# A change to a kernel

A Trainium2 kernel in raw Bass. Each change is traced through the code before it is run; then its result is given, and at the end why.

## The inputs

From the reference program:

~~~python
D_MODEL = 1024
BATCH = 1
SEQ = 1024
DEPTH = 1
N_META = 16
CHUNK = 128
Q_BLOCK = 128
PAD = CHUNK - N_META
D_SSD = 2 * D_MODEL
SSD_HEAD_DIM = 64
H_SSD = D_SSD // SSD_HEAD_DIM
SSD_GROUPS = 4
D_STATE = 128
CONV_K = 4
CONV_DIM = D_SSD + 2 * SSD_GROUPS * D_STATE
H_ATT = 16
ATT_HEAD_DIM = 64
D_ATT = H_ATT * ATT_HEAD_DIM
N_COLS = D_SSD + CONV_DIM + H_SSD + D_ATT + 3 * D_ATT + H_ATT + 2 * D_MODEL
EPS = 1e-6
PLE_DIM = 256
HEAD_DIM = 64
DIFF_HEADS = 4
DIFF_QK = 2 * HEAD_DIM
DIFF_V = 2 * HEAD_DIM
DIFF_WIDTH = DIFF_HEADS * DIFF_V
DIL_HEADS = 8
DIL_WIDTH = DIL_HEADS * HEAD_DIM
DIL_PATTERNS = ((128, 1), (512, 4), (2048, 16))
MIX_WIDTH = DIFF_WIDTH + DIL_WIDTH
NORM_EPS = 1e-6
MASK_VALUE = -1e30
IN_SPLIT_SIZES = (
    DIFF_HEADS * DIFF_QK,
    DIFF_HEADS * DIFF_QK,
    DIFF_WIDTH,
    DIL_WIDTH,
    DIL_WIDTH,
    DIL_WIDTH,
    MIX_WIDTH,
)
IN_WIDTH = sum(IN_SPLIT_SIZES)
_drawn_inputs = setup_inputs
def setup_inputs(seed=0):
    out = dict(first_inputs(seed))
    for name, value in second_inputs(seed + 1).items():
        if name != "x":
            out[name + "_2"] = value
    return out
def setup_inputs(seed=0):
    import zlib
    import numpy as np
    out = dict(_drawn_inputs(seed))
    spreads = {}
    factors = {'mix_norm_g_2': 6.635,
     'diff_q_norm_g_2': 8.0,
     'diff_k_norm_g_2': 8.0,
     'lambda_q1_2': 6.07,
     'lambda_k1_2': 4.399,
     'lambda_k2_2': 3.909,
     'diff_sub_norm_g_2': 8.0,
     'dil_q_norm_g_2': 8.0,
     'dil_k_norm_g_2': 8.0,
     'ple_norm_g_2': 8.0}
    for name, (base, spread) in spreads.items():
        noise = np.random.default_rng([zlib.crc32(name.encode()), seed]).standard_normal(out[name].shape)
        drawn = base * np.exp(spread * noise) if base else spread * noise
        out[name] = __import__('jax').numpy.asarray(drawn.astype(out[name].dtype))
    for name, factor in factors.items():
        out[name] = (out[name] * factor).astype(out[name].dtype)
    return out
~~~

## The kernel

This version passes the check below. Parts that the changes do not touch are left out, as marked.

~~~python
import concourse.bass as bass
from concourse import mybir
from contextlib import ExitStack
import math
F32 = mybir.dt.float32
F32R = mybir.dt.float32r
BF16 = mybir.dt.bfloat16
ALU = mybir.AluOpType
ACT = mybir.ActivationFunctionType
P = 128
D = 1024
T = 1024
META = 16
L = META + T
KT = D // P
CH = T // P
GROUPS, HG = 4, 8
SSD_H, ATT_H = 32, 16
# ... lines 19 to 22 left out
EARLY = 4
HALVES = [(META, META + 512), (META + 512, L)]
# ... lines 25 to 55 left out
def gemm_k(nc, out, w_hi, w_lo, a_hi, a_lo, k, kk=KT, first=True, final=True):
    nc.tensor.matmul(out, w_hi[:, k], a_hi, start=(k == 0 and first), stop=False)
    nc.tensor.matmul(out, w_hi[:, k], a_lo, start=False, stop=False)
    return nc.tensor.matmul(out, w_lo[:, k], a_hi, start=False, stop=(k == kk - 1 and final))
def gemm(nc, out, w_hi, w_lo, a_hi, a_lo, kk=KT):
    for k in range(kk):
        last = gemm_k(nc, out, w_hi, w_lo, a_hi(k), a_lo(k), k, kk)
# ... lines 63 to 66 left out
class Weights:
    def __init__(self, nc, ctx, src):
        self.nc, self.src, self.base = nc, src, -2
        self.raw = ctx.enter_context(nc.sbuf_tensor("w_raw", [P, 2, KT, P], F32))
        self.hi = ctx.enter_context(nc.sbuf_tensor("w_hi", [P, 2, KT, P], F32R))
        self.lo = ctx.enter_context(nc.sbuf_tensor("w_lo", [P, 2, KT, P], F32R))
# ... lines 73 to 82 left out
    def load(self, eng, i, per, n, row=None):
        m = i * per + (self.base + n + 2)
        eng.wait_ge(self.raw_free, m + 1)
        src = self.src[bass.ds(m if row is None else row, 1)].rearrange("a p k -> (a p) k")
        eng.dma_start(self.raw[:, n % 2].rearrange("p k n -> p (k n)"), src).then_inc(self.loaded[n % 2], 16)
    def split(self, eng, i, per, n):
# ... lines 89 to 93 left out
        self.nc.gpsimd.tensor_scalar(self.hi[:, r], self.raw[:, r], 1.0, 1.0, ALU.mult, ALU.mult).then_inc(self.hi_done, 1)
        eng.wait_ge(self.hi_done, m + 1)
        self.nc.gpsimd.tensor_tensor(self.lo[:, r], self.raw[:, r], self.hi[:, r].bitcast(F32),
# ... lines 97 to 99 left out
    def wait(self, eng, i, per, n):
        eng.wait_ge(self.ready, i * per + (self.base + n + 1))
# ... lines 102 to 104 left out
def lead_phase(nc, K, xT, gain, u_hi, u_lo):
    NCH = CH + 1
    with ExitStack() as ctx:
# ... lines 108 to 114 left out
        turned, copied, squared, rooted, inverted, diag_ok, spread, scaled, hi_ok, lo_ok = (s(n) for n in
            ["turned", "copied", "squared", "rooted", "inverted", "diag", "spread", "scaled", "hi", "lo"])
        block = ctx.enter_context(nc.Block())
        ps = K.psum
# ... lines 119 to 125 left out
        def _(sp):
# ... lines 127 to 131 left out
            for dst, src in consts[2:]:
                sp.dma_start(dst[:, :], src).then_inc(late_in, 16)
# ... lines 134 to 140 left out
        def _(pe):
# ... lines 142 to 146 left out
            def first_projection(j, chunks):
                K.W.wait(pe, 0, 0, 2)
                pe.wait_ge(lo_ok, chunks)
                a, b = THIRDS[j]
                gemm(nc, ps[:, 512 * (6 + j):512 * (6 + j) + b - a], K.W.hi[:, 0], K.W.lo[:, 0],
                     lambda k: u_hi[:, k, a:b], lambda k: u_lo[:, k, a:b])
# ... lines 153 to 169 left out
        def _(act):
            def high(c):
                act.wait_ge(scaled, c + 1)
                nc.scalar.activation(u_hi[:, :, cols_of(c)], un[:, c % 2, :, 0:size(c)], ACT.Copy).then_inc(hi_ok, 1)
# ... lines 174 to 187 left out
        def _(dve):
            def low(c):
                dve.wait_ge(hi_ok, c + 1)
                nc.vector.tensor_tensor(u_lo[:, :, cols_of(c)], un[:, c % 2, :, 0:size(c)], u_hi[:, :, cols_of(c)].bitcast(F32),
# ... lines 192 to 221 left out
def ssd_phase(nc, K, u_hi, u_lo, sm):
    NCH, NP = CH + 1, 6 * 3
    with ExitStack() as ctx:
        sb = lambda n, sh, dt=F32: ctx.enter_context(nc.sbuf_tensor(n, sh, dt))
        W = K.W
# ... lines 227 to 271 left out
        ps = K.psum
# ... lines 273 to 327 left out
        def _(pe):
            def project(g, t):
                W.wait(pe, g, 10, t)
                for j, (a, b) in enumerate(THIRDS):
# ... lines 332 to 338 left out
                    gemm(nc, bank(3 * (t % 2) + j, b - a), W.hi[:, t % 2], W.lo[:, t % 2],
                         lambda k: u_hi[:, k, a:b], lambda k: u_lo[:, k, a:b]).then_inc(proj_ok, 1)
            def early_gate(i):
                W.wait(pe, GROUPS - 1, 10, 10 + i)
                for h, (a, b) in enumerate(HALVES):
                    gemm(nc, bank(2 * i + h), W.hi[:, i % 2], W.lo[:, i % 2],
                         lambda k: u_hi[:, k, a:b], lambda k: u_lo[:, k, a:b]).then_inc(fill_mm, 1)
            def project_rows():
                pe.wait_ge(w_split, 1)
                for j, (a, b) in enumerate(THIRDS):
                    gemm(nc, ps[0:SM, 512 * (3 + j):512 * (3 + j) + b - a], whi, wlo,
                         lambda k: u_hi[:, k, a:b], lambda k: u_lo[:, k, a:b]).then_inc(rows_mm, 1)
# ... lines 351 to 371 left out
            def one(g, more):
# ... lines 373 to 402 left out
                def zunit(u):
                    t, h = 6 + u // 2, u % 2
                    if h == 0:
                        W.wait(pe, g, 10, t)
# ... lines 407 to 410 left out
                    a, b = HALVES[h]
                    gemm(nc, bank(0), W.hi[:, t % 2], W.lo[:, t % 2],
                         lambda k: u_hi[:, k, a:b], lambda k: u_lo[:, k, a:b]).then_inc(zproj, 1)
# ... lines 414 to 470 left out
        def _(act):
# ... lines 472 to 474 left out
            def load_sums(g, d):
                src = sums_src[g:g + 1, d - 1] if isinstance(g, int) else sums_src[bass.ds(g, 1), d - 1]
                act.dma_start(sums[:, d % 2], src.to_broadcast([P, HG, P])).then_inc(sums_in[d % 2], 16)
            def take(g, t):
                act.wait_ge(conv_ok, g * 6 + t + 1)
                for j, (a, b) in enumerate(THIRDS):
# ... lines 481 to 483 left out
                    src = bank(6 + j if (g, t) == (0, 0) and j < 2 else 3 * (t % 2) + j, b - a)
                    nc.scalar.activation(raw[:, t % 2, 3 + a:3 + b], src, ACT.Copy).then_inc(raw_ok, 1)
# ... lines 486 to 755 left out
def ssd_out_phase(nc, K, u_hi, u_lo, res, late):
    NY = 16
    with ExitStack() as ctx:
        sb = lambda n, sh, dt=F32: ctx.enter_context(nc.sbuf_tensor(n, sh, dt))
        W = K.W
# ... lines 761 to 764 left out
        hi_ok, lo_ok, done, copied, stored = s("hi"), s("lo"), s("done"), s("copied"), K.pssd_st
        gate_mm, gate_ok, gate_st = s("gate_mm"), s("gate_copied"), s("gate_stored")
        gate_bank = lambda i, h: ps[:, 2048 + 1024 * i + 512 * h:2048 + 1024 * i + 512 * h + 512]
        block = ctx.enter_context(nc.Block())
        ps = K.psum
# ... lines 770 to 785 left out
        def _(pe):
            W.wait(pe, 0, NY, -1)
            for h, (a, b) in enumerate(HALVES):
                gemm(nc, gate_bank(1, h), W.hi[:, 1], W.lo[:, 1], lambda k: u_hi[:, k, a:b], lambda k: u_lo[:, k, a:b]).then_inc(gate_mm, 1)
            for h in range(2):
                for f in range(8):
                    pe.wait_ge(copied, h * 8 + f + 1)
                    for p in range(2):
                        W.wait(pe, h, NY, 2 * f + p)
                        for k in range(KT):
                            if f == 0:
                                pe.wait_ge(lo_ok, h * NY + 8 * p + k + 1)
                            last = gemm_k(nc, ps[:, 512 * (f % 4):512 * (f % 4 + 1)], W.hi[:, p], W.lo[:, p],
# ... lines 799 to 801 left out
        def _(act):
# ... lines 803 to 820 left out
            def late_gate(i):
                for j in range(2):
# ... lines 823 to 826 left out
                    nc.scalar.activation(late[:, i, 512 * j:512 * j + 512], gate_bank(i, j), ACT.Copy).then_inc(gate_ok, 1)
# ... lines 828 to 847 left out
            for k in range(8, NY):
                split(1, k)
            for f in range(8):
                release(16 + 2 * f)
                finish(1, f)
        @block.vector
        def _(dve):
            for k in range(2 * NY):
                dve.wait_ge(hi_ok, k + 1)
                nc.vector.tensor_tensor(y_lo[:, k % NY], yraw[:, k % NY], y_hi[:, k % NY].bitcast(F32), ALU.subtract).then_inc(lo_ok, 1)
def pieces_of(n):
    return [(a, min(a + 512, n)) for a in range(0, n, 512)]
def run_passes(eng, n, one):
    with eng.Fori(0, n // 2 - 1) as i:
        one(i * 2, 0, True)
        one(i * 2 + 1, 1, True)
    one(n - 2, 0, True)
    one(n - 1, 1, False)
def fox_phase(nc, K, u_hi, u_lo, fm):
    PAIRS = ATT_H // 2
    units = [(0, kb) for kb in range(5)] + [(1, kb) for kb in range(9)]
    NU = len(units)
    first = lambda h, kb: max(512 * h, P * kb - META)
    rows = lambda h, kb: META if kb == 4 + 4 * h else P
    pieces = [[(0, 0, 144, 0), (1, 0, 272, 144)], [(2, 0, 400, 0), (3, 512, 528, 400)], [(3, 0, 512, 0)],
              [(4, 0, 512, 0)], [(4, 512, 656, 0), (5, 512, 784, 144), (7, 1024, 1040, 416)], [(5, 0, 512, 0)],
              [(6, 0, 512, 0)], [(6, 512, 912, 0)], [(7, 0, 512, 0)], [(7, 512, 1024, 0)]]
    NI, NM = len(pieces), len(pieces) + 2
    opens = {}
    for x in range(NI):
        for i, a, e, o in pieces[x]:
            opens.setdefault(i, (x, a))
    SLOT, TURN = [0, 1, 2, 3, 5, 6, 7, 8, 9, 10], [4, 11]
    AT_STEP = {5: 0, 6: 1, 7: 2, 8: 3, 10: 4, 11: 5, 12: 6, 13: 7}
    G1, Q0, G2, Q1, K0, K1, K2, Z0, Z1, V0, V1, V2, G0 = range(13)
    NP, PRE = 13, 12
    cols = {Q0: HALVES[0], Q1: HALVES[1], K0: THIRDS[0], K1: THIRDS[1], K2: THIRDS[2], Z0: HALVES[0], Z1: HALVES[1],
            V0: THIRDS[0], V1: THIRDS[1], V2: THIRDS[2]}
    tile = {Q0: 0, Q1: 0, K0: 1, K1: 1, K2: 1, Z0: 2, Z1: 2, V0: 3, V1: 3, V2: 3}
    starts, ends, lows = (Q0, K0, Z0, V0), (Q1, K2, Z1, V2), [Q0, Q1, K0, K1, K2]
    parts = lambda us: [(u, k) for u in us for k in range(KT)]
    head, rest = parts(lows), parts([Z0, Z1, V0, V1, V2])
    share = [head[8 * x:8 * x + 8] for x in range(5)]
    for n in (4, 4, 4, 4, 4, 5, 6, 9, 0):
# ... lines 892 to 898 stand in the diff
        sb = lambda n, sh, dt=F32: ctx.enter_context(nc.sbuf_tensor(n, sh, dt))
        W = K.W
        q_hi, q_lo = sb("f_qhi", [P, 2, T], F32R), sb("f_qlo", [P, 2, T], F32R)
        k_hi, k_lo = sb("f_khi", [P, 2, L], F32R), sb("f_klo", [P, 2, L], F32R)
        vT, zT = sb("f_vT", [P, L]), fm[:, 0]
        V, acc = sb("f_v", [P, CH + 1, 2, 64]), sb("f_sum", [P, 2, 2, 512])
        ncb = sb("f_decay", [P, 2, L])
        ek, eq = sb("f_keyrows", [P, 2, L], F32R), sb("f_queryrows", [P, T], F32R)
        mn = sb("f_max", [P, CH, P])
        junk = sb("f_junk", [P, 2, 512])
        pt = sb("f_exp", [P, 2, 2, 512])
        num, den = fm[:, 1, 0:512], fm[:, 1, 512:T]
        yt = sb("f_y", [P, 2, 512])
        s = lambda n: semaphore(nc, ctx, "f_" + n)
        const_ok, nc_in, ek_in = s("const"), s("decay_in"), [s("rows_in0"), s("rows_in1")]
        max_mm, max_ok, rows_ok = s("max_mm"), s("max_read"), s("rows")
        proj_mm, proj_act, proj_low = s("proj_mm"), s("proj_act"), s("proj_low")
        st_ok, exp_ok, pv_ok, o_ok = s("scores"), s("exp"), s("values"), s("o_copied")
        acc_ok, sum_ok = s("accumulated"), s("summed")
        d_ok = s("sums_copied")
        z_ok, den_ok, num_ok, y_ok = s("z"), s("den"), s("num"), s("y")
        stored = [s("stored0"), s("stored1")]
        carried, cleared = s("carried"), s("cleared")
        block = ctx.enter_context(nc.Block())
        ps = K.psum
        ST, MX, OB, FB = 0, 1024, 2048, 3072
        bank_of = lambda n, w: ps[:, FB + 512 * (n % 2):FB + 512 * (n % 2) + w]
        u_bank = lambda p, r, u, more, w: ps[:, ST:ST + w] if isinstance(p, int) and (p, u) == (-1, Q0) else bank_of(place(r, u, more), w)
# ... lines 927 to 932 stand in the diff
        @block.sync
        def _(sp):
            def lines(g, r):
                for j in range(2):
                    src = nc_src[g, j:j + 1] if isinstance(g, int) else nc_src[bass.ds(g, 1), j]
                    sp.dma_start(ncb[:, j], src.to_broadcast([P, L])).then_inc(nc_in, 16)
                for j in range(2):
                    src = row_src[g, j] if isinstance(g, int) else row_src[bass.ds(g, 1), j].rearrange("g a l -> (g a) l")
                    sp.dma_start(ek[64 * j + 1:64 * j + 3, r].bitcast(F32), src).then_inc(ek_in[r], 16)
            for n in range(2):
                W.load(sp, 0, 0, n)
            sp.wait_ge(const_ok, 1)
            lines(0, 0)
            for n in range(2, 4):
                W.load(sp, 0, 0, n)
            def section(i, q):
                for n in range(2):
                    W.load(sp, i, 8, 4 + 4 * q + n)
                sp.wait_ge(max_ok, (i * 2 + q) * NI + NI + 1)
                lines(i * 2 + q + 1, 1 - q)
                for n in range(2, 4):
                    W.load(sp, i, 8, 4 + 4 * q + n)
            for i in range(PAIRS // 2 - 1):
                section(i, 0)
                section(i, 1)
            section(PAIRS // 2 - 1, 0)
            for r in range(2):
                sp.wait_ge(K.pssd_st[r], 16 * 8)
                sp.wait_ge(stored[r], 16 * PAIRS + 16 - 16 * r)
        @block.gpsimd
        def _(pool):
            for h in range(PAIRS):
                for n in range(4):
                    W.split(pool, h, 4, n)
        def passes(one):
            for i in range(PAIRS // 2 - 1):
                one(i * 2, 0, True, True)
                one(i * 2 + 1, 1, True, True)
            one(PAIRS - 2, 0, True, False)
            one(PAIRS - 1, 1, False, False)
        @block.tensor
        def _(pe):
            def part(p, r, u, k, more=True):
                a, b = cols[u]
                n = 4 * p + 3 + tile[u] if more else 4 * p + 3
                if isinstance(p, int) and p < 0 and u in lows:
                    n = tile[u]
                w = n % 2 if isinstance(p, int) else (1 + (tile[u] if more else 0)) % 2
                if k == 0:
                    if not (isinstance(p, int) and (p, u) == (-1, Q1)):
                        free_bank(p, u, more)
                    if u in starts:
                        W.wait(pe, 0, 0, n)
                last = gemm_k(nc, u_bank(p, r, u, more, b - a), W.hi[:, w], W.lo[:, w],
                              u_hi[:, k, a:b], u_lo[:, k, a:b], k)
                if k == KT - 1:
                    last.then_inc(proj_mm, 1)
            def free_bank(p, u, more=True):
                if more and u - 2 in lows:
# ... lines 992 to 997 stand in the diff
                bank = bank_of(place(r, u, more), 512)
                for c in range(4 * g, min(4 * g + 4, CH + 1)):
                    n = P if c < CH else META
                    last = nc.tensor.transpose(bank[0:n, P * (c % 4):P * (c % 4 + 1)], vT[:, P * c:P * c + n], K.ident[:, :])
                last.then_inc(proj_mm, 1)
            def scores(p, r, x):
                h, kb = units[x]
                n, q0, e = rows(h, kb), first(h, kb), 512 * h + 512
                if x == 0:
                    pe.wait_ge(proj_low, p * 5 + 5)
                    pe.wait_ge(ek_in[r], p * 16 + 32 - 16 * r)
                if x in (0, 5):
                    pe.wait_ge(rows_ok, p * 2 + h + 2)
                pe.wait_ge(exp_ok, p * NU + x + (0 if ahead(p, x) else 1))
                if n == META:
                    pe.sem_inc(carried, 1)
                kc = slice(P * kb, P * kb + n)
                c0 = q0 - (P * kb - META)
                masked = c0 < n
                st = score_bank(p, x)
                out = lambda j, a, b: ps[0:n, st + 512 * j + a - 512 * h:st + 512 * j + b - 512 * h]
                for t, (ka, qa) in enumerate([(k_hi, q_hi), (k_hi, q_lo), (k_lo, q_hi)]):
                    for j in range(2):
                        nc.tensor.matmul(out(j, q0, e), ka[64 * j:64 * j + 64, r, kc], qa[64 * j:64 * j + 64, r, q0:e], start=(t == 0), stop=False)
                for j in range(2):
                    last = nc.tensor.matmul(out(j, q0, e), ek[64 * j:64 * j + 64, r, kc], eq[64 * j:64 * j + 64, q0:e], start=False, stop=not masked)
                if masked:
                    for m in range(1 if n <= 64 else 2):
                        d1 = min(64 * m + 64, n)
                        for j in range(2):
                            last = nc.tensor.matmul(out(j, q0, q0 + d1 - c0), K.halfid[64 * j:64 * j + 64, m, 0:n],
                                                    K.maskq[64 * j:64 * j + 64, m, c0:d1], start=False, stop=(m == 1 or n <= 64))
                last.then_inc(st_ok, 1)
            def maxima(g, r, x):
                if x == 0:
                    pe.wait_ge(nc_in, g * 32 + 32)
                    pe.wait_ge(rows_ok, g * 2 + 1)
                if x == 4:
                    pe.wait_ge(rows_ok, g * 2 + 2)
                if x in (0, 1, 4):
                    pe.wait_ge(proj_act, index(g - 1, {0: K0, 1: K1, 4: K2}[x]) + 1)
                pe.wait_ge(max_ok, g * NI + x + 1)
                for i, a, e, o in pieces[x]:
                    d0, d1 = max(a, META + P * i), min(e, META + P * (i + 1))
# ... lines 1042 to 1051 left out
                last.then_inc(max_mm, 1)
            def turn_maxima(g, h):
                pe.wait_ge(max_ok, g * NI + (4 if h == 0 else 10) + 1)
                for m in range(4):
                    last = nc.tensor.transpose(ps[:, MX + P * m:MX + P * (m + 1)], mn[:, 4 * h + m], K.ident[:, :])
                last.then_inc(max_mm, 1)
            def values(p, x, more):
                h, kb = units[x]
                n, q0 = rows(h, kb), first(h, kb) - 512 * h
                if kb == 0:
                    pe.wait_ge(o_ok, p * 2 + h + 1)
                if x == 0:
                    pe.wait_ge(proj_act, index(p - 1, G0) + 1)
                if x in (4, 13):
                    pe.wait_ge(proj_act, index(p, G1 if x == 4 else G2, more) + 1)
                pe.wait_ge(exp_ok, p * NU + x + 2)
                for j in range(2):
                    last = nc.tensor.matmul(ps[64 * j:64 * j + 64, OB + q0:OB + 512], V[0:n, kb, j],
                                            pt[0:n, x % 2, j, q0:512], start=(kb == 0), stop=(kb == 4 + 4 * h))
                last.then_inc(pv_ok, 1)
            def sums(p, h):
                pe.wait_ge(acc_ok, p * NU + (5 if h == 0 else 14) + NU)
                pe.wait_ge(d_ok, p * 2 + h + 2)
                for j in range(2):
                    last = nc.tensor.matmul(ps[64 * j:64 * j + 64, OB + 512:OB + 1024], K.ones[:, 0:64], acc[:, h, j], start=True, stop=True)
                last.then_inc(sum_ok, 1)
            def one(p, r, more, after):
                for x in range(NU):
                    if x + 1 < NU:
                        scores(p, r, x + 1)
                    elif more:
                        scores(p + 1, 1 - r, 0)
                    if x < 2:
                        maxima(p, r, 8 + x)
                    if more and x in AT_STEP:
                        maxima(p + 1, 1 - r, AT_STEP[x])
                    if x == 2:
                        turn_maxima(p, 1)
                    if more and x == 9:
                        turn_maxima(p + 1, 0)
                    if x == 1:
                        sums(p - 1, 1)
                    if x == 6:
                        sums(p, 0)
                    if x < 2:
# ... lines 1097 to 1102 stand in the diff
                else:
                    sums(p, 1)
            one.eng = pe
            pe.sem_inc(pv_ok, NU)
            for u in lows:
                for k in range(KT):
                    part(-1, 1, u, k)
                if u == Q0:
                    pe.wait_ge(proj_mm, 1)
                    pe.sem_inc(proj_mm, 1)
            pe.wait_ge(const_ok, 1)
            pe.wait_ge(proj_mm, 6)
            pe.sem_inc(proj_mm, 2)
            for x, u in enumerate([V0, V1, V2]):
                for k in range(KT):
                    part(-1, 1, u, k)
                maxima(0, 0, x)
            maxima(0, 0, 3)
            turn_values(-1, 1, G0)
            turn_maxima(0, 0)
            for x in range(4, 8):
                maxima(0, 0, x)
            scores(0, 0, 0)
            passes(one)
        @block.scalar
        def _(act):
            def empty(p, r, u, more=True):
                n = index(p, u, more)
                bank = lambda w: u_bank(p, r, u, more, w)
                act.wait_ge(proj_mm, n + 1)
                if u in ends:
                    act.sem_inc(W.used, 1)
                if u in (G0, G1, G2):
                    g = (G0, G1, G2).index(u)
                    act.wait_ge(pv_ok, p * NU + (NU + 9 if g == 0 else 13 if g == 1 else 14))
                    m, rs = (4, P) if g < 2 else (1, META)
                    src = bank(512)[0:rs, 0:P * m].rearrange("p (c t d) -> p c t d", c=m, t=2)
                    for j in range(2):
                        last = nc.scalar.activation(V[0:rs, 4 * g:4 * g + m, j], src[:, :, j], ACT.Copy)
                    last.then_inc(proj_act, 1)
                    return
                a, b = cols[u]
                if u in (Z0, Z1):
                    act.wait_ge(y_ok, p * 2 + u - Z0 + 1)
                dst = {0: q_hi[:, 1 - r, a - META:b - META], 1: k_hi[:, 1 - r, a:b], 2: zT[:, a - META:b - META], 3: vT[:, a:b]}[tile[u]]
                nc.scalar.activation(dst, bank(b - a), ACT.Copy).then_inc(proj_act, 1)
            def exps(p, x):
                h, kb = units[x]
                n, q0 = rows(h, kb), first(h, kb) - 512 * h
                act.wait_ge(st_ok, p * NU + x + 1)
                act.wait_ge(pv_ok, p * NU + x - 1 + NU)
                act.wait_ge(acc_ok, p * NU + x - 1 + NU)
                st = score_bank(p, x)
                src = ps[0:n, st:st + 1024].rearrange("p (j c) -> p j c", j=2)
                nc.scalar.activation(pt[0:n, x % 2, :, q0:512], src[:, :, q0:512], ACT.Exp, scale=0.125).then_inc(exp_ok, 1)
# ... lines 1158 to 1160 left out
            def copy_out(p, h):
                act.wait_ge(pv_ok, p * NU + (5 if h == 0 else 14) + NU)
# ... lines 1163 to 1172 left out
            def step(p, r, x, more):
                if x == 5:
                    copy_out(p, 0)
                if x + 1 < NU:
# ... lines 1177 to 1187 left out
                if x == 9:
                    act.wait_ge(proj_act, index(p, Z1, more) + 1)
# ... lines 1190 to 1192 left out
                for u, k in share_of(x, more):
# ... lines 1194 to 1197 left out
            def one(p, r, more, after):
                for x in range(4, NU):
# ... lines 1200 to 1211 left out
            for u in lows:
                empty(-1, 1, u)
                if u == Q0:
                    act.wait_ge(proj_act, 1)
                    act.sem_inc(proj_act, 1)
            act.wait_ge(proj_low, 5)
            act.sem_inc(proj_act, 2)
# ... lines 1219 to 1226 left out
        def _(dve):
            def low(p, r, u):
                a, b = cols[u]
                dve.wait_ge(proj_act, index(p, u) + 1)
                hi, lo = ((q_hi, q_lo) if tile[u] == 0 else (k_hi, k_lo))
                c = slice(a - META, b - META) if tile[u] == 0 else slice(a, b)
                nc.vector.tensor_tensor(lo[:, 1 - r, c], u_bank(p, r, u, True, b - a), hi[:, 1 - r, c].bitcast(F32), ALU.subtract).then_inc(proj_low, 1)
# ... lines 1234 to 1246 left out
            def accumulate(p, x):
                h, kb = units[x]
                n, q0 = rows(h, kb), first(h, kb) - 512 * h
                dve.wait_ge(exp_ok, p * NU + x + 2)
                to, src = acc[0:n, h, :, q0:512], pt[0:n, x % 2, :, q0:512]
                if kb == 0:
                    dve.wait_ge(sum_ok, p * 2 + h + 1)
                    nc.vector.tensor_copy(to, src).then_inc(acc_ok, 1)
                else:
                    dve.wait_ge(acc_ok, p * NU + x + NU)
                    nc.vector.tensor_tensor(to, to, src, ALU.add).then_inc(acc_ok, 1)
# ... lines 1258 to 1268 left out
            def step(p, r, x, more):
# ... lines 1270 to 1278 left out
                for u, k in share_of(x, more):
                    if k == KT - 1 and u in lows:
                        low(p, r, u)
            def one(p, r, more, after):
                for x in range(4, NU):
# ... lines 1284 to 1295 left out
            dve.sem_inc(acc_ok, NU)
# ... lines 1297 to 1312 left out
                maxima(0, x)
            for x in range(4):
                step(0, 0, x, True)
            passes(one)
def merge_phase(nc, K, u_hi, u_lo, fm, h_hi, h_lo):
    with ExitStack() as ctx:
        sb = lambda n, sh, dt=F32: ctx.enter_context(nc.sbuf_tensor(n, sh, dt))
        W = K.W
        raw = sb("m_raw", [P, 4, T])
        y_hi, y_lo = sb("m_yhi", [P, KT, T], F32R), sb("m_ylo", [P, KT, T], F32R)
        pssd = sb("m_pssd", [P, 2, T])
        sg, sa = sb("m_sg", [P, T]), sb("m_sa", [P, T])
        bias = sb("m_bias", [P, 2 * KT])
        s = lambda n: semaphore(nc, ctx, "m_" + n)
        y_in, hi_ok, lo_ok, p_in = [s(f"yin{k}") for k in range(4)], s("hi"), s("lo"), [s("pin0"), s("pin1")]
        b_in, unit, sig_ok, g1_ok, g2_ok, gm, m_ok = s("bin"), s("unit"), s("sig"), s("g1"), s("g2"), s("gm"), s("m")
        stored = [s("stored0"), s("stored1")]
        early, early_in = fm, s("early_in")
        zT, num, den = fm[:, 0, 512:T], fm[:, 1, 0:512], fm[:, 1, 512:T]
        taken, last_ok = s("taken"), s("last_pair")
        m_in, mh_ok, ml_ok = [s(f"merged_in{i}") for i in range(2)], s("merged_hi"), s("merged_lo")
        head = lambda k: raw[:, k // 2, 512 * (k % 2):512 * (k % 2) + 512] if k < 6 else pssd[:, k % 2, 0:512]
        FULL = KT - EARLY // 2
        units_to = lambda f: 6 * min(f, FULL) + 2 * max(f - FULL, 0)
        out_bank = lambda f: 0 if f == KT - 1 else 2048
        block = ctx.enter_context(nc.Block())
        ps = K.psum
        def store(act, f):
            act.wait_ge(m_ok, f + 1)
            act.dma_start(K.s["merged"][f], pssd[:, f % 2]).then_inc(stored[f % 2], 16)
            if f + 2 < KT:
                act.wait_ge(stored[f % 2], 16 * (f // 2 + 1))
                act.dma_start(pssd[:, f % 2], K.s["pssd"][f + 2]).then_inc(p_in[f % 2], 16)
        @block.sync
        def _(sp):
            sp.dma_start(bias[:, :], K.d["gate_bias"]).then_inc(b_in, 16)
            for n in range(3 * KT - EARLY):
                W.load(sp, 0, 0, n)
                if n == 4:
                    sp.wait_ge(last_ok, 3)
                    sp.dma_start(early[:, :, :], K.s["gates"].rearrange("i p t -> p i t")).then_inc(early_in, 16)
        @block.gpsimd
        def _(pool):
            for n in range(3 * KT - EARLY):
# ... lines 1357 to 1364 stand in the diff
                        pe.wait_ge(sig_ok, 4 * f + 2 * n + 2)
                    else:
                        if f == KT - 1:
                            pe.wait_ge(sig_ok, 4 * FULL + 2)
                        pe.wait_ge(g2_ok, 2 * f + 2 if f < KT - 1 else 2 * f)
                        if f == 0:
                            pe.wait_ge(lo_ok, KT)
                    wl, wh = W.lo[:, t % 2], W.hi[:, t % 2]
                    for h in range(2):
                        if n < 2:
                            act_hi = lambda k: u_hi[:, k, META + 512 * h:META + 512 * (h + 1)]
                            act_lo = lambda k: u_lo[:, k, META + 512 * h:META + 512 * (h + 1)]
                        else:
                            act_hi = lambda k: y_hi[:, k, 512 * h:512 * (h + 1)]
                            act_lo = lambda k: y_lo[:, k, 512 * h:512 * (h + 1)]
                        o = (1024 * n if n < 2 else out_bank(f)) + 512 * h
                        gemm(nc, ps[:, o:o + 512], wh, wl, act_hi, act_lo).then_inc(unit, 1)
            for u in range(2):
                W.wait(pe, 0, 0, 3 * KT - EARLY + u)
                for k in range(KT):
                    if u == 0:
                        pe.wait_ge(ml_ok, k + 1)
                    gemm_k(nc, ps[:, 3072 + 512 * u:3584 + 512 * u], W.hi[:, u], W.lo[:, u], h_hi[:, k, 0:512], h_lo[:, k, 0:512], k)
        @block.scalar
        def _(act):
            def high(k):
                nc.scalar.activation(h_hi[:, k, 0:512], head(k), ACT.Copy).then_inc(mh_ok, 1)
            act.sem_inc(sig_ok, 4)
            nc.scalar.activation(den, ps[:, 2560:3072], ACT.Copy).then_inc(taken, 1)
            nc.scalar.activation(num, ps[:, 2048:2560], ACT.Copy).then_inc(taken, 1)
            for k in range(4):
                act.dma_start(raw[:, k], K.s["yatt"][k]).then_inc(y_in[k], 16)
            for k in range(2):
                act.dma_start(pssd[:, k], K.s["pssd"][k]).then_inc(p_in[k], 16)
            for k in range(KT):
                act.wait_ge(y_in[k % 4], 16 * (k // 4 + 1))
                if k == KT - 1:
                    act.wait_ge(last_ok, 3)
                nc.scalar.activation(y_hi[:, k], raw[:, k % 4], ACT.Copy).then_inc(hi_ok, 1)
                if 1 <= k <= 4:
                    act.wait_ge(lo_ok, k)
                    n = 512 if k == 4 else T
                    act.dma_start(raw[:, k - 1, 0:n], K.s["yatt"][k + 3][:, 0:n]).then_inc(y_in[k - 1], 16)
            act.wait_ge(b_in, 16)
            for f in range(KT):
                for n in range(2):
                    for h in range(2):
                        if f < FULL:
                            act.wait_ge(unit, 6 * f + 2 * n + h + 1)
                            if h == 1:
                                act.sem_inc(W.used, 1)
                        else:
# ... lines 1417 to 1423 stand in the diff
                if f == KT - 2:
                    act.wait_ge(lo_ok, KT)
                    heads = raw[:, 0:3].rearrange("p a (b c) -> p (a b) c", b=2)
                    for i in range(2):
                        act.dma_start(heads[:, 3 * i:3 * i + 3], K.s["merged"].rearrange("k p t -> p k t")[:, 3 * i:3 * i + 3, 0:512]).then_inc(m_in[i], 16)
                    act.wait_ge(unit, 6 * FULL - 2)
                    for k in range(6):
                        act.wait_ge(m_in[k // 3], 16)
                        high(k)
                if f == KT - 1:
                    high(6)
                    act.wait_ge(g2_ok, 2 * KT + 1)
                    high(7)
                act.wait_ge(unit, units_to(f + 1))
                act.sem_inc(W.used, 1)
            store(act, KT - 1)
            for f in (KT - 2, KT - 1):
                act.wait_ge(stored[f % 2], 64)
        @block.vector
        def _(dve):
            dve.sem_inc(g2_ok, 2)
            dve.wait_ge(taken, 2)
            nc.vector.reciprocal(den, den).then_inc(last_ok, 1)
            dve.wait_ge(last_ok, 1)
            nc.vector.tensor_tensor(num, num, den, ALU.mult).then_inc(last_ok, 1)
            for k in range(KT):
                if k == 4:
                    dve.wait_ge(lo_ok, 4)
                    dve.wait_ge(last_ok, 2)
                    nc.vector.tensor_tensor(raw[:, 3, 512:T], num, zT, ALU.mult).then_inc(last_ok, 1)
                dve.wait_ge(hi_ok, k + 1)
                nc.vector.tensor_tensor(y_lo[:, k], raw[:, k % 4], y_hi[:, k].bitcast(F32), ALU.subtract).then_inc(lo_ok, 1)
            def low(k):
                dve.wait_ge(mh_ok, k + 1)
                nc.vector.tensor_tensor(h_lo[:, k, 0:512], head(k), h_hi[:, k, 0:512].bitcast(F32), ALU.subtract).then_inc(ml_ok, 1)
            for f in range(KT):
                dve.wait_ge(p_in[f % 2], 16 * (f // 2 + 1))
                p = pssd[:, f % 2]
                for h in range(2):
                    c = slice(512 * h, 512 * (h + 1))
                    dve.wait_ge(sig_ok, 4 + 4 * f + h + 1)
                    nc.vector.tensor_tensor(p[:, c], p[:, c], sg[:, c], ALU.mult).then_inc(g1_ok, 1)
                for k in {KT - 2: range(6), KT - 1: [6]}.get(f, []):
                    low(k)
                for h in range(2):
                    c = slice(512 * h, 512 * (h + 1))
                    dve.wait_ge(unit, units_to(f + 1) - 1 + h)
# ... lines 1471 to 1480 left out
def post_phase(nc, K, a_hi, a_lo, o1, x1, row_of):
# ... lines 1482 to 1487 left out
    with ExitStack() as ctx:
        sb = lambda n, sh, dt=F32: ctx.enter_context(nc.sbuf_tensor("o_" + n, sh, dt))
        W = K.W
# ... lines 1491 to 1498 left out
        hi_ok, lo_ok, unit, copied, squared, summed = (s(n) for n in ["hi", "lo", "unit", "copied", "squared", "summed"])
# ... lines 1500 to 1503 left out
        ps = K.psum
# ... lines 1505 to 1508 left out
        def _(sp):
# ... lines 1510 to 1520 left out
            for n in range(4, UNITS):
                W.load(sp, 0, 0, n, row_of(n + 2))
                for k in squares_in.get(n - 1, []):
# ... lines 1524 to 1532 left out
        def _(pe):
# ... lines 1534 to 1539 left out
            pe.sem_inc(unit, 2)
            for u in range(2, UNITS):
                W.wait(pe, 0, 0, u)
                least(pe, copied, u - 1)
                c = half_of(u)
                for k in range(KT):
                    if u == KT:
                        pe.wait_ge(lo_ok, k + 1)
                    last = gemm_k(nc, bank(OUT + u % 2), W.hi[:, u % 2], W.lo[:, u % 2], a_hi[:, k, c], a_lo[:, k, c], k)
                    if u == 12 and k == 3:
                        total_x()
                last.then_inc(unit, 1)
# ... lines 1552 to 1555 left out
        def _(act):
# ... lines 1557 to 1559 left out
            def root(n, src):
                nc.scalar.activation(rs[:, :], src, ACT.Sqrt, scale=1.0 / D, bias=K.eps[:, 0:1]).then_inc(rooted, 1)
            for u in range(UNITS):
# ... lines 1563 to 1571 left out
                for k in squares_in.get(u, []):
# ... lines 1573 to 1578 left out
                for k in highs_in.get(u, []):
                    act.wait_ge(un_ok, k + 1)
                    nc.scalar.activation(a_hi[:, k, FIRST], un[:, k % 2], ACT.Copy).then_inc(h_hi, 1)
                act.wait_ge(unit, u + 1)
# ... lines 1583 to 1649 left out
def mixers_phase(nc, K, u_hi, u_lo, strips, pt, S, o1, x1, row_of):
    PASSES, DIFF, U, SPAN = 8, 4, 16, 2 * T - P
# ... lines 1652 to 1655 left out
    place = lambda q, g: order(q).index(g)
    number_of = lambda q, g: 4 * q + [n for n in order(q) if n <= GQ1].index(g)
# ... lines 1658 to 1661 left out
    parts = lambda q: [8, 8, 8, 8, 8, 3, 5, 4, 4, 4, 4, 0, 0, 0, 0, 0] if q == 0 else [5, 5, 5, 5, 4, 4, 4, 4, 4, 3, 3, 3, 3, 4, 4, 4]
    totals_x = {(1, 4): [0], (1, 8): [1, 2], (2, 4): [3, 4], (2, 8): [5, 6, 7]}
    def share(q, x):
        n = sum(parts(q)[:x])
        return [(order(q)[i // KT], i % KT) for i in range(n, n + parts(q)[x])]
# ... lines 1667 to 1698 left out
    def pieces(p, x):
        if x < 5 and p >= 0:
            return [(p, 11 + x)]
        if p < 0:
            return [(0, a) for a in {8: [0], 9: [1], 10: [2, 3], 11: [4, 5], 12: [6, 7], 13: [8], 14: [9], 15: [10]}.get(x, [])]
        return [(p + 1, a) for a in pass_pieces.get(x, [])] if p + 1 < PASSES else []
    with ExitStack() as ctx:
        sb = lambda n, sh, dt=F32: ctx.enter_context(nc.sbuf_tensor("a_" + n, sh, dt))
        W = K.W
# ... lines 1708 to 1721 left out
        sq_ok, rs_ok, rs_c, un_ok, hi_ok, lo_ok = s("squared"), s("rs"), s("rs_chain"), s("scaled"), s("hi"), s("lo")
# ... lines 1723 to 1731 left out
        ps = K.psum
        ST, MX, OB, GB = 0, 1024, 2048, 3072
# ... lines 1734 to 1743 left out
        p_hi, p_lo = (lambda k, h, o=o: u_hi[:, o + 2 * k + h, 512:T] for o in (0, 4))
        pw_hi, pw_lo = (u_lo[:, o:o + 4, 512:T] for o in (0, 4))
# ... lines 1746 to 1766 left out
        def _(sp):
            sp.dma_start(par[:, 0], K.d["par_diff"]).then_inc(par_in, 16)
            sp.dma_start(par[:, 1], K.d["par_dil"]).then_inc(par_in, 16)
            def load_strips(q):
# ... lines 1771 to 1774 left out
                for j in range(1 if diff(q) else 2):
                    src = K.d["strips"][q if diff(q) else DIFF + 2 * (q - DIFF) + j]
                    sp.dma_start(strips[:, q % 2, j], src).then_inc(strip_in[q % 2], 16)
# ... lines 1778 to 1829 left out
        def _(pool):
            def split_rows(q, g):
                c = number_of(q, g)
                if g in (GK0, GK1):
                    at = slice(512 * g, 512 * g + 512)
                    hi, lo = k_hi[:, q % 2, at], k_lo[:, q % 2, at]
                    least(pool, st_ok, 16 * (q - 1))
                else:
                    n = 2 * q + g - GQ0
                    hi, lo = q_hi[:, n % 3], q_lo[:, n % 3]
                    least(pool, st_ok, 16 * (q - 1) + (8 if g == GQ1 else 0))
                pool.wait_ge(un_ok, c + 1)
                nc.gpsimd.tensor_copy(hi, un[:, c % 2]).then_inc(hi_ok, 1)
                pool.wait_ge(hi_ok, c + 1)
                nc.gpsimd.tensor_tensor(lo, un[:, c % 2], hi.bitcast(F32), ALU.subtract).then_inc(lo_ok, 1)
# ... lines 1845 to 1863 left out
        def _(pe):
            def project(q, g, k):
                n = 8 * q + place(q, g)
                a = 512 * (g % 2)
                if k == 0:
                    least(pe, gfree, n - 1)
                    if q == 0 or g % 2 == 0:
                        W.wait(pe, 0, 0, tile_of(q, g))
# ... lines 1872 to 1874 left out
                last = gemm_k(nc, gbank(n), W.hi[:, w], W.lo[:, w], u_hi[:, k, a:a + 512], u_lo[:, k, a:a + 512], k)
# ... lines 1876 to 1972 left out
            for p in range(-1, PASSES):
                q = p + 1
                for x in range(U):
                    X = nexts(p, x)
                    gemms = share(q, x) if q < PASSES else []
# ... lines 1978 to 1987 left out
                    for n, (g, k) in enumerate(gemms):
# ... lines 1989 to 1992 left out
                        for j in totals_x.get((x, n + 1), []) if p < 0 else []:
# ... lines 1994 to 2011 left out
            for u in range(2):
                W.wait(pe, 0, 0, 36 + u)
                for k in range(KT):
                    if u == 0:
                        pe.wait_ge(mix_lo, k + 1)
                    gemm_k(nc, ps[:, 512 * u:512 * u + 512], W.hi[:, u], W.lo[:, u], u_hi[:, k, 0:512], u_lo[:, k, 0:512], k)
        @block.scalar
        def _(act):
# ... lines 2020 to 2041 left out
            def serve(it):
# ... lines 2043 to 2056 left out
                if kind == "T":
                    least(act, pv_ok, 16 * (q - 1) + (12 if g == 0 else 16))
                    src = small(it).rearrange("p (c t d) -> p c t d", c=4, t=2)
                    nc.scalar.activation(V[:, 4 * g:4 * g + 4], src, ACT.Copy).then_inc(sfree, 1)
# ... lines 2061 to 2116 left out
            def highs_x(ks):
                for k in ks:
                    act.wait_ge(unx_ok, k + 1)
                    nc.scalar.activation(u_hi[:, k, 512:T], unx(k), ACT.Copy).then_inc(hix_ok, 1)
# ... lines 2121 to 2136 left out
            def high_mix(k):
# ... lines 2138 to 2141 left out
                nc.scalar.activation(u_hi[:, k, 0:512], mixed(k), ACT.Copy).then_inc(mix_hi, 1)
# ... lines 2143 to 2151 left out
            for p in range(-1, PASSES):
                q = p + 1
                for x in range(U):
# ... lines 2155 to 2183 left out
                    for g, k in share(q, x) if q < PASSES else []:
# ... lines 2185 to 2199 left out
        def _(dve):
# ... lines 2201 to 2205 left out
            def low_mix(k):
                dve.wait_ge(mix_hi, k + 1)
                tt(u_lo[:, k, 0:512], mixed(k), u_hi[:, k, 0:512].bitcast(F32), ALU.subtract).then_inc(mix_lo, 1)
# ... lines 2209 to 2321 left out
            def low_x(k):
                dve.wait_ge(hix_ok, k + 1)
                tt(u_lo[:, k, 512:T], unx(k), u_hi[:, k, 512:T].bitcast(F32), ALU.subtract).then_inc(lox_ok, 1)
# ... lines 2325 to 2373 left out
def tail_phase(nc, K, xr, a_hi, a_lo):
# ... lines 2375 to 2377 left out
    with ExitStack() as ctx:
        sb = lambda n, sh, dt=F32: ctx.enter_context(nc.sbuf_tensor("t_" + n, sh, dt))
        W = K.W
# ... lines 2381 to 2388 left out
        hi_ok, lo_ok, unit, added, squared, summed = (s(n) for n in ["hi", "lo", "unit", "added", "squared", "summed"])
# ... lines 2390 to 2395 left out
        ps = K.psum
# ... lines 2397 to 2435 left out
        def _(pe):
# ... lines 2437 to 2446 left out
            pe.sem_inc(unit, 2)
            for u in range(2, UNITS):
                W.wait(pe, 0, 0, u)
                least(pe, added, u - 3)
                c = half_of(u)
                for k in range(KT):
                    if u == KT:
                        pe.wait_ge(lo_ok, k + 1)
                    last = gemm_k(nc, unit_bank(u), W.hi[:, u % 2], W.lo[:, u % 2], a_hi[:, k, c], a_lo[:, k, c], k)
                last.then_inc(unit, 1)
                if u == KT:
                    total(0)
            for v in range(UNITS):
                f, c = v % KT, half_of(v)
                W.wait(pe, 0, 0, UNITS + v)
# ... lines 2462 to 2465 left out
                for k in range(KT):
                    if v % KT == 0:
                        pe.wait_ge(r_lo, KT * (v // KT) + k + 1)
                    last = gemm_k(nc, bank(v % 2), W.hi[:, v % 2], W.lo[:, v % 2], a_hi[:, k, c], a_lo[:, k, c], k)
# ... lines 2470 to 2476 left out
        def _(act):
# ... lines 2478 to 2491 left out
            for u in range(UNITS):
# ... lines 2493 to 2497 left out
                for k in roots_of.get(u - KT - 1, []):
                    normed_high(0, k)
                act.wait_ge(unit, u + 1)
# ... lines 2501 to 2505 left out
            for v in range(UNITS):
                if v == 1:
                    root(1)
                for k in roots_of.get(v - 1, []):
# ... lines 2510 to 2518 left out
        def _(dve):
# ... lines 2520 to 2541 left out
            for u in range(UNITS):
# ... lines 2543 to 2547 left out
                normed(0, roots_of.get(u - KT - 1, []))
                dve.wait_ge(x_in[u] if u < KT else x1_in, 16)
                dve.wait_ge(unit, u + 1)
# ... lines 2551 to 2557 left out
            for v in range(UNITS):
                if v == 1:
                    invert(1)
                normed(1, roots_of.get(v - 1, []))
# ... lines 2562 to 2567 left out
def program(nc, d, s):
    K = Kernel(d, s)
    with ExitStack() as top:
# ... lines 2571 to 2577 left out
        K.W = Weights(nc, top, K.d["w_all"])
        uh = sb("u_h", [P, 2 * KT * L], F32R)
        u_hi, u_lo = (uh[:, i * KT * L:(i + 1) * KT * L].rearrange("p (k t) -> p k t", k=KT) for i in range(2))
# ... lines 2581 to 2583 left out
        with ExitStack() as one:
# ... lines 2585 to 2587 left out
            with ExitStack() as c0:
                sm = c0.enter_context(nc.sbuf_tensor("ssd_small", [P, GROUPS, 4, CH + 1, HG], F32))
                with ExitStack() as c1:
                    xT = c1.enter_context(nc.sbuf_tensor("xT", [P, KT, L], F32))
                    lead_phase(nc, K, xT, K.gains[:, 0:KT], u_hi, u_lo)
                    clear_semaphores(nc)
                K.W.base = 0
                ssd_phase(nc, K, u_hi, u_lo, sm)
# ... lines 2596 to 2598 left out
            ssd_out_phase(nc, K, u_hi, u_lo, fm[:, 3].rearrange("p (r c) -> p r c", r=2), fm[:, 1:3])
            clear_semaphores(nc)
            K.W.base = K.W.base + 32
            fox_phase(nc, K, u_hi, u_lo, fm)
            clear_semaphores(nc)
            K.W.base = K.W.base + 4 * KT
            merge_phase(nc, K, u_hi, u_lo, fm, h_hi, h_lo)
# ... lines 2606 to 2711 left out
~~~

## The check

Each version is built for the chip and then run in the instruction-level simulator with its race detector on. The run must end, and the outputs must be finite and agree with the reference within bounds. A version can fail by a data race, a semaphore race, a deadlock, NaN or inf, wrong values, a read of memory that it has not written, or a refusal by the build. The simulator fills memory that was never written with NaN and refuses most reads of bytes that still belong to an earlier tile.

## Change 1, to the kernel above

~~~diff
--- before.py
+++ after.py
@@ -892,7 +892,7 @@
         share.append(rest[:n])
         rest = rest[n:]
     assert not rest and len(share) == NU
-    share_of = lambda x, more: [it for it in share[x] if more or it[0] in (Z0, Z1)]
+    share_of = lambda x, more: share[x] if more else parts([Z0, Z1])[4 * (x - 2):4 * (x - 2) + 4] if x >= 2 else []
     turn_of = lambda u, more: u if more else (G1, G2, Z0, Z1).index(u)
     index = lambda p, u, more=True: p * NP + PRE + turn_of(u, more)
     with ExitStack() as ctx:
@@ -927,6 +927,9 @@
         place = lambda r, u, more=True: PRE - r + turn_of(u, more)
         ahead = lambda p, x: isinstance(p, int) and p == PAIRS - 1 and x >= 5
         score_bank = lambda p, x: MX if ahead(p, x) and x % 2 == 1 else ST
+        gate_bank = lambda h: ps[:, FB + 512 * h:FB + 512 * h + 512]
+        gate_parts = [(h, k) for h in range(2) for k in range(KT)]
+        GATE_AT = {x: gate_parts[2 * (x - 6):2 * (x - 6) + 2] for x in range(6, NU)}
         nc_src = K.s["nc"].rearrange("(g j) l -> g j l", j=2)
         row_src = K.s["ech"].rearrange("(g j) a l -> g j a l", j=2)
         y_dst = K.s["yatt"]
@@ -992,6 +995,13 @@
                     pe.wait_ge(proj_low, p * 5 + 5 + lows.index(u - 2) + 1)
                 else:
                     least(pe, proj_act, index(p, u, more) - 1)
+            def merge_gate(p, h, k):
+                a, b = HALVES[h]
+                if k == 0:
+                    if h == 0:
+                        W.wait(pe, 0, 0, 4 * PAIRS)
+                    pe.wait_ge(proj_act, index(p, Z1, False) + 1)
+                gemm_k(nc, gate_bank(h), W.hi[:, 0], W.lo[:, 0], u_hi[:, k, a:b], u_lo[:, k, a:b], k)
             def turn_values(p, r, u, more=True):
                 g = (G0, G1, G2).index(u)
                 free_bank(p, u, more)
@@ -1097,6 +1107,9 @@
                         turn_values(p, r, (G1, G2)[x], more)
                     for u, k in share_of(x, more):
                         part(p, r, u, k, more)
+                    if not more:
+                        for h, k in GATE_AT.get(x, []):
+                            merge_gate(p, h, k)
                     values(p, x, more)
                 if more:
                     turn_values(p, r, G0)
@@ -1357,8 +1370,9 @@
                 W.split(pool, 0, 0, n)
         @block.tensor
         def _(pe):
+            pe.sem_inc(unit, 2)
             for f in range(KT):
-                for n in range(3) if f < FULL else [2]:
+                for n in (range(3) if f else (1, 2)) if f < FULL else [2]:
                     t = 3 * f + n if f < FULL else 3 * FULL + f - FULL
                     W.wait(pe, 0, 0, t)
                     if n < 2:
@@ -1417,7 +1431,8 @@
                             act.wait_ge(early_in, 16)
                         if f >= 1:
                             act.wait_ge(g1_ok if n == 0 else g2_ok, 2 * f if n == 0 else 2 * f + 2)
-                        src = ps[:, 1024 * n + 512 * h:1024 * n + 512 * (h + 1)] if f < FULL else early[:, 2 * (f - FULL) + n, 512 * h:512 * (h + 1)]
+                        o = 3072 if (f, n) == (0, 0) else 1024 * n
+                        src = ps[:, o + 512 * h:o + 512 * (h + 1)] if f < FULL else early[:, 2 * (f - FULL) + n, 512 * h:512 * (h + 1)]
                         nc.scalar.activation((sa if n else sg)[:, 512 * h:512 * (h + 1)], src, ACT.Sigmoid, bias=bias[:, KT * n + f:KT * n + f + 1]).then_inc(sig_ok, 1)
                 if f >= 1:
                     store(act, f - 1)
~~~

### Trace

1. Hunks in order.
 - `share_of`: last-pass Z0/Z1 parts move to x=2..5.
 - `gate_bank`: a name for PSUM columns 3072..4095, banks 6 and 7; `gate_parts`, `GATE_AT`: the gate's (h, k) parts and the steps x that run them.
 - `merge_gate`: waits on `W.ready` and `proj_act`, then writes those banks from `W.hi/lo[:, 0]` and `u_hi/u_lo`.
 - `one` on PE: calls it when `not more`.
 - merge PE: `sem_inc(unit, 2)`, and f=0 runs n in (1, 2).
 - merge ACT: the (0,0) sigmoid reads from 3072.

2. New share, by hand. `parts([Z0, Z1])` has 16 entries. x=2 gives Z0 k0..3, x=3 Z0 k4..7, x=4 Z1 k0..3, x=5 Z1 k4..7. From x=6 the slice is empty, and x=0,1 give []. The old one ended Z0 at x=6 and Z1 at x=8. With `more` true the list is unchanged.

3. Is bank 6/7 free for Z0 at x=2? In the last pass `index(7, u, False)` starts at 7*13+12 = 103: G1 103, G2 104, Z0 105, Z1 106. PE issues G1 at x=0 and G2 at x=1 before any Z. `free_bank` waits `proj_act` >= 104 for Z0 (G1 emptied) and >= 105 for Z1 (G2 emptied). With r=1 the places are 11, 12, 13, 14, so Z0 shares G1's bank and Z1 shares G2's. The banks match the waits.

4. Does ACT empty G2 before Z0? The line is left out. In full passes the order G1, Q0, G2, Q1 is forced, with Q0 ending at x=0 and Q1 at x=1, so G2 belongs at or before x=1. Z0 now ends at x=3, later than that. `empty(G2)` waits for `pv_ok` 7*14+14 = 112, which is unit 13 of pair 6 given the initial 14; PE reached that before pass 7.

5. Steps 0 to 3 of ACT's next pair run under the previous pass; the flag `after` exists for this (`one(PAIRS - 2, 0, True, False)`), so step 3 of pair 7 should use the short list. Those lines are left out, but G1/G2 of pair 7 need the same flag for their indices.

6. Can moving Z earlier deadlock or overwrite `zT`? `empty` waits `y_ok` >= p*2+u-Z0+1: 15 for Z0 and 16 for Z1. Pair 0 waits 1 and 2, so the count is offset by 2, and 15/16 mean y(6,0) and y(6,1). The wait protects the old `zT` bytes. The question is whether y(6,1) can complete while ACT stands at step 5. PE issues `sums(6, 1)` at x=1 of pass 7, ahead of the gates. Output is copied to the single buffer `num`, and ACT's `copy_out(7, 0)` sits at the start of step 5, before `empty(Z1)`. Since `num` feeds y(6,1), that copy must already be held until y(6,1) has consumed it. So the new wait asks for almost nothing that step 5 did not ask for already. The DVE lines that issue y are left out; no cycle appears in what is printed.
 For Z0 at step 3: `values(7, 0)` needs pair 6's second output copied, and that copy needs y(6,0) past `num`. ACT's `exps(7, 2)` in step 1 waits for that value, so y(6,0) is earlier too.

7. PE's new stop. At x=6, k=0, it waits `proj_act` >= 106+1 = 107, Z1 emptied. ACT needs for this: `copy_out(7, 0)` (pv of unit 4, issued by PE at x=4), `exps(7, 6)` (`st_ok` from PE step 5, pv unit 4, accumulation 4), and `proj_mm` for Z1 (PE step 5). All precede the stop in PE order. `sums(7, 0)` at x=6 is also issued before it. No loop back to `values(7, 6)`.

8. Weights for the gate. `load` uses m = base+n+2 while `wait` n is met by tile base+n. Fox loads n=0..31, hence tiles base+2..base+33; merge's base is 32 more, so its tiles 0 and 1 are loaded and split in fox. `W.wait(pe, 0, 0, 32)` asks `ready` >= base+33, exactly what merge's tile 0 asked. Slot: 32 is even and `W.hi[:, 0]` fits. Z of pass 7 is tile 4*7+3 = 31, slot 1. Tile 32 replaces tile 30, V of pass 6, whose `used` comes from `empty(V2)`. The raw load n=30 follows `max_ok` >= 6*10+11 = 71, reached before pass 7's x=6. The split can complete.
 Could tile 34 overwrite slot 0 early? It is split in merge after the block end.

9. The gate groups. `GATE_AT` for x=6..13 gives two parts each, 16 in total: h=0 at x=6..9, h=1 at x=10..13. Each group has its own bank, with `start` at k=0 and `stop` at k=7. Three matmuls per k, as in `gemm`. HALVES (16,528),(528,1040) equal META+512h, so the numbers equal merge's. Who else uses banks 6 and 7 afterwards? `turn_values(G0)` is under `if more`; scores use ST or MX; values and sums use OB up to 3071; `low` touches only lows. ACT and DVE do not meet the gate's bank there.

10. Is the last gate matmul finished before merge reads it? It carries no increment. It is followed on PE by `values` and `sums(p, 1)`, whose last matmul increments `sum_ok`, and matmuls complete in program order (the Trainium skill, TensorE page). Merge's ACT reads `ps[:, 2560:3072]`, written by that same last `sums`, with no semaphore of its own, so the block boundary must already cover the later matmul.

11. Merge counts. PE adds 2 to `unit`; ACT's f=0, n=0 waits are 1 and 2, n=1 waits 3 and 4, met by the gemms of n=1; n=2 gives 5 and 6 = `units_to(1)`. The tile numbers t=1, 2 remain, slot 1 then 0. ACT still adds `W.used` at h==1 for tile 0. n=1 waits `sig_ok` >= 0+2+2 = 4, met by `act.sem_inc(sig_ok, 4)`. f=1, n=0 waits 6, the two sigmoids of (0,0). All increments of `unit` come from PE in queue order, so no foreign increment can meet a wait.

12. The late reuse of 3072 in merge (two closing units) waits `ml_ok`, which follows `mh_ok` from ACT's `high`, issued after the f=0 sigmoid and chained by `sig_ok`. Ordered. Matmul operands are the same F32R kinds, and no SBUF is added.

13. Weighing. The riskiest access is the gate's write into bank 6 at x=6; `pe.wait_ge(proj_act, index(p, Z1, False) + 1)` closes it. The remaining risk is the unseen position of y(6,1) on DVE, which `copy_out(7, 0)` already bounds. The forecast is that it passes.

Verdict before the run: it passes the check (chance of passing: 85 in 100).

### Result

The version passed the check.

## Why change 1 passed

A near version deadlocked:

~~~text
DeadlockException: Deadlock detected!
simulate(): machine quiescent with 40 timeline(s) still parked — deadlock:
  core 0 I-13656: parked on SemWait { wait: SyncWait { sync_type: semaphore, id: 210, ant_name: Some("f_proj_act"), wait_mode: sem_ge_imm, wait_value: Some(107), wait_reg: None }, receive_overhead_ns: 29 }
  core 0 I-
~~~

From that version to this one:

~~~diff
--- before.py
+++ after.py
@@ -893,5 +893,5 @@
         rest = rest[n:]
     assert not rest and len(share) == NU
-    share_of = lambda x, more: [it for it in share[x] if more or it[0] in (Z0, Z1)]
+    share_of = lambda x, more: share[x] if more else parts([Z0, Z1])[4 * (x - 2):4 * (x - 2) + 4] if x >= 2 else []
     turn_of = lambda u, more: u if more else (G1, G2, Z0, Z1).index(u)
     index = lambda p, u, more=True: p * NP + PRE + turn_of(u, more)
~~~

The weak place is PE waiting, inside its own queue, for work that it must issue itself. At x=6 of the last pass, `merge_gate` runs `pe.wait_ge(proj_act, index(p, Z1, False) + 1)`, which is 7*13+12+3+1 = 107: ACT must have emptied Z1. ACT can do that only after Z1's eighth k step increments `proj_mm`.

The new `share_of` gives `parts([Z0, Z1])[4 * (x - 2):4 * (x - 2) + 4]`: Z0 at x=2 and 3, Z1 at x=4 and 5. Z1 is fully issued before the wait, and ACT's step 5 depends on nothing that PE issues later, as far as the printed lines show.

The near version kept `share[x]` filtered to Z0 and Z1. Its sizes 4, 4, 4, 4 from x=5 put Z0 at x=5 and 6, and Z1 at x=7 and 8. PE therefore stopped at x=6 with no Z1 matmul issued, and 107 was unreachable. The message shows exactly `f_proj_act` with `wait_value: Some(107)`. The parked instruction is likely PE's gate wait, since the message names no engine.

The deciding rule comes from the code: a wait in an in-order instruction stream cannot be met by work placed behind it.

On a chip. No chip run of this version is shown, and a pass in the simulator leaves that open.

The trace in hindsight. The forecast was right. Steps 2 and 7 decided it: step 2 placed the old Z1 end at x=8 and the new one at x=5, and step 7 checked that every need of the 107 wait lies before it in PE order. Step 4 (order of G2 and Z0 on ACT), step 5 (which list ACT's early steps take) and step 6 (the offset of 2 in `y_ok`, the copy into `num`) rested on left-out lines. Step 10 inferred the cover of the block boundary. The result settles for the simulator that the earlier Z1 causes no deadlock through y(6,1). Step 13 called the gate's write the riskiest access; the near run shows that the wait guarding it carried the liveness risk which step 7 had closed.

To carry over. When new work on an engine's queue waits for another engine to finish a unit, check that the same queue issues every piece of that unit before the wait in the pass where it runs, by listing the work-sharing table step by step.
